# Start-up modulation columns: the last block's contraction divided between TensorE and VectorE, with the normalised-x products moved earlier in VectorE's order

A Trainium2 kernel in raw Bass, reviewed for correctness before it was run.

## The reference

~~~python
import jax
import jax.numpy as jnp
from jax import lax
import numpy as np
D_MODEL = 1024
BATCH = 1
SEQ = 256
DEPTH = 2
D_FF = 2816
RWKV_HEADS = 8
RWKV_HEAD_DIM = 64
RWKV_WIDTH = RWKV_HEADS * RWKV_HEAD_DIM
RWKV_DECAY_RANK = 32
RWKV_A_RANK = 32
RWKV_GATE_RANK = 96
MLSTM_HEADS = 4
MLSTM_HEAD_DIM = 128
MLSTM_WIDTH = MLSTM_HEADS * MLSTM_HEAD_DIM
MLSTM_CONV = 4
MLSTM_CHUNK = 128
RWKV_COLS = 3 * RWKV_WIDTH + RWKV_DECAY_RANK + RWKV_A_RANK + RWKV_GATE_RANK
MLSTM_COLS = 4 * MLSTM_WIDTH + 2 * MLSTM_HEADS
GATE_COLS = 2 * D_MODEL
N_IN = RWKV_COLS + MLSTM_COLS + GATE_COLS
RMS_EPS = 1e-6
RWKV_GN_EPS = 64e-5
MLSTM_NORM_EPS = 1e-5
L2_EPS = 1e-12
kernel_name = 'hybrid_rwkv7_mlstm_macaron_adaln'
def rms_norm(x, g):
    xf = x.astype(jnp.float32)
    y = xf * lax.rsqrt(jnp.mean(xf * xf, axis=-1, keepdims=True) + RMS_EPS)
    return (y * g.astype(jnp.float32)).astype(x.dtype)
def modulate(h, shift, scale):
    return h * (1 + scale[:, None, :]) + shift[:, None, :]
def swiglu(h, w_in, w_out):
    gate, up = jnp.split(h @ w_in, 2, axis=-1)
    return (jax.nn.silu(gate) * up) @ w_out
def head_norm(y, eps):
    mu = jnp.mean(y, axis=-1, keepdims=True)
    yc = y - mu
    return yc * lax.rsqrt(jnp.mean(yc * yc, axis=-1, keepdims=True) + eps)
def causal_depthwise_conv(x, w, b):
    width, chans = w.shape
    y = lax.conv_general_dilated(x, w[:, None, :], window_strides=(1,), padding=[(width - 1, 0)],
                                 dimension_numbers=('NWC', 'WIO', 'NWC'), feature_group_count=chans)
    return y + b
def rwkv7_recurrence(r, w, k, v, a, b):
    bsz, _, heads, n = r.shape
    def step(s, inp):
        r_t, w_t, k_t, v_t, a_t, b_t = inp
        sa = jnp.einsum('bhvk,bhk->bhv', s, a_t)
        s = s * w_t[:, :, None, :] + sa[..., None] * b_t[:, :, None, :] + v_t[..., None] * k_t[:, :, None, :]
        return s, jnp.einsum('bhvk,bhk->bhv', s, r_t)
    xs = tuple(jnp.moveaxis(t, 1, 0) for t in (r, w, k, v, a, b))
    s0 = jnp.zeros((bsz, heads, n, n), jnp.float32)
    _, y = lax.scan(step, s0, xs)
    return jnp.moveaxis(y, 0, 1)
def rwkv7_branch(p, mu, w0, w_up, a0, a_up, g_up, k_k, k_a, r_k, ln_g, ln_b):
    bsz, t_len, _ = p.shape
    hd = (bsz, t_len, RWKV_HEADS, RWKV_HEAD_DIM)
    pf = p.astype(jnp.float32)
    prev = jnp.pad(pf, ((0, 0), (1, 0), (0, 0)))[:, :-1]
    pf = pf + (prev - pf) * mu
    o1 = RWKV_WIDTH
    o4 = 3 * o1 + RWKV_DECAY_RANK
    o5 = o4 + RWKV_A_RANK
    r, k, v, w_lo, a_lo, g_lo = jnp.split(pf, [o1, 2 * o1, 3 * o1, o4, o5], axis=-1)
    w = w0 + jnp.tanh(w_lo) @ w_up
    w = -jax.nn.softplus(-w) - 0.5
    decay = jnp.exp(-jnp.exp(w))
    a = jax.nn.sigmoid(a0 + a_lo @ a_up)
    g = jax.nn.sigmoid(g_lo) @ g_up
    kk = (k * k_k).reshape(hd)
    kk = kk / jnp.maximum(jnp.sqrt(jnp.sum(kk * kk, axis=-1, keepdims=True)), L2_EPS)
    k = k * (1 + (a - 1) * k_a)
    r, k, v, decay, a = (t.reshape(hd) for t in (r, k, v, decay, a))
    y = rwkv7_recurrence(r, decay, k, v, -kk, kk * a)
    y = head_norm(y, RWKV_GN_EPS).reshape(bsz, t_len, RWKV_WIDTH) * ln_g + ln_b
    bonus = (jnp.sum(r * k * r_k, axis=-1, keepdims=True) * v).reshape(bsz, t_len, RWKV_WIDTH)
    return (y + bonus) * g
def mlstm_branch(p, conv_w, conv_b, gate_b, ln_g):
    bsz, t_len, _ = p.shape
    nh, dh, blk = MLSTM_HEADS, MLSTM_HEAD_DIM, MLSTM_CHUNK
    nc = t_len // blk
    wd = MLSTM_WIDTH
    pf = p.astype(jnp.float32)
    qk, v, o, gates = jnp.split(pf, [2 * wd, 3 * wd, 4 * wd], axis=-1)
    qk = jax.nn.silu(causal_depthwise_conv(qk, conv_w.astype(jnp.float32), conv_b))
    q, k = jnp.split(qk, 2, axis=-1)
    i_pre, f_pre = jnp.split(gates + gate_b, 2, axis=-1)
    def chunks(t):
        t = t.reshape((bsz, nc, blk, nh) + t.shape[3:])
        return jnp.moveaxis(t, 3, 1)
    q = chunks(q.reshape(bsz, t_len, nh, dh)) * dh ** -0.5
    k = chunks(k.reshape(bsz, t_len, nh, dh))
    v = chunks(v.reshape(bsz, t_len, nh, dh))
    log_i = chunks(i_pre)
    log_f = jax.nn.log_sigmoid(chunks(f_pre))
    b = jnp.cumsum(log_f, axis=-1)
    b_end = b[..., -1]
    causal = jnp.tril(jnp.ones((blk, blk), dtype=bool))
    d = jnp.where(causal, b[..., :, None] - b[..., None, :] + log_i[..., None, :], -jnp.inf)
    g_end = b_end[..., None] - b + log_i
    def step(carry, inp):
        c_st, n_st, m_st = carry
        k_c, v_c, g_c, be = inp
        m_new = jnp.maximum(be + m_st, jnp.max(g_c, axis=-1))
        keep = jnp.exp(be + m_st - m_new)
        wgt = jnp.exp(g_c - m_new[..., None])
        c_new = keep[..., None, None] * c_st + jnp.einsum('bhl,bhld,bhle->bhde', wgt, k_c, v_c)
        n_new = keep[..., None] * n_st + jnp.einsum('bhl,bhld->bhd', wgt, k_c)
        return (c_new, n_new, m_new), (c_st, n_st, m_st)
    init = (jnp.zeros((bsz, nh, dh, dh), jnp.float32), jnp.zeros((bsz, nh, dh), jnp.float32),
            jnp.full((bsz, nh), -jnp.inf, jnp.float32))
    xs = (jnp.moveaxis(k, 2, 0), jnp.moveaxis(v, 2, 0), jnp.moveaxis(g_end, 2, 0), jnp.moveaxis(b_end, 2, 0))
    _, (c_prev, n_prev, m_prev) = lax.scan(step, init, xs)
    c_prev = jnp.moveaxis(c_prev, 0, 2)
    n_prev = jnp.moveaxis(n_prev, 0, 2)
    m_prev = jnp.moveaxis(m_prev, 0, 2)
    m_inter = b + m_prev[..., None]
    m_t = jnp.maximum(m_inter, jnp.max(d, axis=-1))
    scores = jnp.einsum('bhcld,bhcsd->bhcls', q, k) * jnp.exp(d - m_t[..., None])
    inter = jnp.exp(m_inter - m_t)
    num = jnp.einsum('bhcls,bhcse->bhcle', scores, v) + inter[..., None] * jnp.einsum('bhcld,bhcde->bhcle', q, c_prev)
    den = jnp.sum(scores, axis=-1) + inter * jnp.einsum('bhcld,bhcd->bhcl', q, n_prev)
    h = num / jnp.maximum(jnp.abs(den), jnp.exp(-m_t))[..., None]
    h = jnp.moveaxis(h, 1, 3).reshape(bsz, t_len, nh, dh)
    h = head_norm(h, MLSTM_NORM_EPS).reshape(bsz, t_len, wd) * ln_g
    return jax.nn.sigmoid(o) * h
def token_mixer(h, w_in, rwkv_mu, rwkv_w0, rwkv_w_up, rwkv_a0, rwkv_a_up, rwkv_g_up, rwkv_k_k, rwkv_k_a,
                rwkv_r_k, rwkv_ln_g, rwkv_ln_b, mlstm_conv_w, mlstm_conv_b, mlstm_gate_b, mlstm_ln_g,
                branch_w_rwkv, branch_w_mlstm, w_out):
    p = h @ w_in
    p_r, p_m, p_g = jnp.split(p, [RWKV_COLS, RWKV_COLS + MLSTM_COLS], axis=-1)
    y_r = rwkv7_branch(p_r, rwkv_mu, rwkv_w0, rwkv_w_up, rwkv_a0, rwkv_a_up, rwkv_g_up, rwkv_k_k, rwkv_k_a,
                       rwkv_r_k, rwkv_ln_g, rwkv_ln_b) @ branch_w_rwkv
    y_m = mlstm_branch(p_m, mlstm_conv_w, mlstm_conv_b, mlstm_gate_b, mlstm_ln_g) @ branch_w_mlstm
    g_r, g_m = jnp.split(jax.nn.sigmoid(p_g.astype(jnp.float32)), 2, axis=-1)
    return ((g_r * y_r + g_m * y_m) @ w_out).astype(h.dtype)
def setup_inputs(seed: int = 0) -> dict:
    key = jax.random.key(seed)
    ks = jax.random.split(key, 32)
    f32 = jnp.float32
    def nrm(k, shape, scale):
        return jax.random.normal(k, shape, f32) * scale
    dm, w, mw = D_MODEL, RWKV_WIDTH, MLSTM_WIDTH
    return {
        'x': nrm(ks[0], (BATCH, SEQ, dm), 1.0),
        'c': nrm(ks[1], (BATCH, dm), 1.0),
        'ada_w': nrm(ks[2], (DEPTH, dm, 9 * dm), 0.1 * dm ** -0.5),
        'ada_b': nrm(ks[3], (DEPTH, 9 * dm), 0.02),
        'norm_g': 1.0 + nrm(ks[4], (DEPTH, 3, dm), 0.02),
        'ffn_w_in': nrm(ks[5], (DEPTH, 2, dm, 2 * D_FF), dm ** -0.5),
        'ffn_w_out': nrm(ks[6], (DEPTH, 2, D_FF, dm), D_FF ** -0.5),
        'mix_w_in': nrm(ks[7], (DEPTH, dm, N_IN), dm ** -0.5),
        'rwkv_mu': jax.random.uniform(ks[8], (DEPTH, RWKV_COLS), f32, 0.1, 0.9),
        'rwkv_w0': jnp.linspace(-6.0, -1.0, w, dtype=f32)[None, :] + nrm(ks[9], (DEPTH, w), 0.1),
        'rwkv_w_up': nrm(ks[10], (DEPTH, RWKV_DECAY_RANK, w), 0.1 * RWKV_DECAY_RANK ** -0.5),
        'rwkv_a0': nrm(ks[11], (DEPTH, w), 0.1),
        'rwkv_a_up': nrm(ks[12], (DEPTH, RWKV_A_RANK, w), 0.5 * RWKV_A_RANK ** -0.5),
        'rwkv_g_up': nrm(ks[13], (DEPTH, RWKV_GATE_RANK, w), RWKV_GATE_RANK ** -0.5),
        'rwkv_k_k': 0.85 + nrm(ks[14], (DEPTH, w), 0.02),
        'rwkv_k_a': 1.0 + nrm(ks[15], (DEPTH, w), 0.02),
        'rwkv_r_k': nrm(ks[16], (DEPTH, RWKV_HEADS, RWKV_HEAD_DIM), 0.1),
        'rwkv_ln_g': 1.0 + nrm(ks[17], (DEPTH, w), 0.02),
        'rwkv_ln_b': nrm(ks[18], (DEPTH, w), 0.02),
        'mlstm_conv_w': nrm(ks[19], (DEPTH, MLSTM_CONV, 2 * mw), MLSTM_CONV ** -0.5),
        'mlstm_conv_b': nrm(ks[20], (DEPTH, 2 * mw), 0.02),
        'mlstm_gate_b': jnp.concatenate([
            nrm(ks[21], (DEPTH, MLSTM_HEADS), 0.1),
            jnp.linspace(3.0, 6.0, MLSTM_HEADS, dtype=f32)[None, :] + nrm(ks[22], (DEPTH, MLSTM_HEADS), 0.1)],
            axis=-1),
        'mlstm_ln_g': 1.0 + nrm(ks[23], (DEPTH, mw), 0.02),
        'branch_w_rwkv': nrm(ks[24], (DEPTH, w, dm), w ** -0.5),
        'branch_w_mlstm': nrm(ks[25], (DEPTH, mw, dm), mw ** -0.5),
        'mix_w_out': nrm(ks[26], (DEPTH, dm, dm), dm ** -0.5),
        'final_g': 1.0 + nrm(ks[27], (dm,), 0.02),
    }
def reference(x, c, ada_w, ada_b, norm_g, ffn_w_in, ffn_w_out, mix_w_in, rwkv_mu, rwkv_w0, rwkv_w_up,
              rwkv_a0, rwkv_a_up, rwkv_g_up, rwkv_k_k, rwkv_k_a, rwkv_r_k, rwkv_ln_g, rwkv_ln_b,
              mlstm_conv_w, mlstm_conv_b, mlstm_gate_b, mlstm_ln_g, branch_w_rwkv, branch_w_mlstm,
              mix_w_out, final_g):
    cond = jax.nn.silu(c)
    for l in range(DEPTH):
        mod = cond @ ada_w[l] + ada_b[l]
        sh0, sc0, gt0, sh1, sc1, gt1, sh2, sc2, gt2 = jnp.split(mod, 9, axis=-1)
        h = modulate(rms_norm(x, norm_g[l, 0]), sh0, sc0)
        x = x + (0.5 * (1 + gt0))[:, None, :] * swiglu(h, ffn_w_in[l, 0], ffn_w_out[l, 0])
        h = modulate(rms_norm(x, norm_g[l, 1]), sh1, sc1)
        x = x + (1 + gt1)[:, None, :] * token_mixer(
            h, mix_w_in[l], rwkv_mu[l], rwkv_w0[l], rwkv_w_up[l], rwkv_a0[l], rwkv_a_up[l], rwkv_g_up[l],
            rwkv_k_k[l], rwkv_k_a[l], rwkv_r_k[l], rwkv_ln_g[l], rwkv_ln_b[l], mlstm_conv_w[l], mlstm_conv_b[l],
            mlstm_gate_b[l], mlstm_ln_g[l], branch_w_rwkv[l], branch_w_mlstm[l], mix_w_out[l])
        h = modulate(rms_norm(x, norm_g[l, 2]), sh2, sc2)
        x = x + (0.5 * (1 + gt2))[:, None, :] * swiglu(h, ffn_w_in[l, 1], ffn_w_out[l, 1])
    return rms_norm(x, final_g)
_drawn_inputs = setup_inputs
def setup_inputs(seed=0):
    import zlib
    import numpy as np
    out = dict(_drawn_inputs(seed))
    spreads = {}
    factors = {'rwkv_w_up': 8.0,
     'rwkv_a0': 3.052,
     'rwkv_k_k': 8.0,
     'rwkv_k_a': 6.574,
     'rwkv_ln_g': 7.608,
     'rwkv_ln_b': 7.234,
     'mlstm_conv_b': 8.0,
     'mlstm_ln_g': 7.039,
     'final_g': 3.113}
    for name, (base, spread) in spreads.items():
        noise = np.random.default_rng([zlib.crc32(name.encode()), seed]).standard_normal(out[name].shape)
        drawn = base * np.exp(spread * noise) if base else spread * noise
        out[name] = jnp.asarray(drawn.astype(out[name].dtype))
    for name, factor in factors.items():
        out[name] = (out[name] * factor).astype(out[name].dtype)
    return out
~~~

## The kernel before

This version passed the check below.

Parts that the change does not touch are left out, as marked.

~~~python
from contextlib import ExitStack
import numpy as np
import concourse.bass as bass
from concourse import mybir
F32 = mybir.dt.float32
ALU = mybir.AluOpType
ACT = mybir.ActivationFunctionType
AXX = mybir.AxisListType.X
P = 128
D = 1024
KT = D // P
T = 256
TT = T // P
DEPTH = 2
FF = 2816
NC = FF // P
SLOTS = 4
SLOT = 3 * D
ROUNDS = NC // SLOTS
TAIL = NC - ROUNDS * SLOTS
RW = 512
NH = 4
C_WA = 3 * RW
C_G = C_WA + 64
C_Q = C_G + 96
C_K = C_Q + 512
C_V = C_K + 512
C_O = C_V + 512
C_IF = C_O + 512
C_GR = C_IF + 8
C_GM = C_GR + D
PROJ = [
# ... lines 33 to 43 left out
WIDE = [max(at + w for _, w, at in block) for block in PROJ]
N_PROJ = len(PROJ)
U_GATES = NC + N_PROJ
U_BRANCH = U_GATES + KT
U_OUT = U_BRANCH + 4
N_MIX = N_PROJ + KT + 4 + 4
USES = NC + N_MIX + NC
FILL = [3] * NC + [len(b) for b in PROJ] + [2] * KT + [1] * 4 + [1] * 4 + [3] * NC
HELD_FROM, HELD_TO = NC + 4, U_BRANCH + 2
def ring_slots():
    slots, last, held, had = [], [-SLOTS + s for s in range(SLOTS)], [], []
    for u in range(DEPTH * USES):
        if u % USES == HELD_FROM:
            held.append(min(range(SLOTS), key=lambda s: last[s]))
            had.append(last[held[-1]])
        withheld = held[-1] if HELD_FROM <= u % USES < HELD_TO else None
        slot = min((s for s in range(SLOTS) if s != withheld), key=lambda s: last[s])
        slots.append((slot, last[slot]))
        last[slot] = u
    return slots, held, had
RING, HELD, HELD_BEFORE = ring_slots()
GATE_PLACES = (("num", 36), ("heads", 4), ("masks 0 a", 8), ("masks 0 b", 4), ("inverse 0 p", 2), ("inverse 0 a", 2), ("inverse 0 b", 2),
               ("inverse 0 c", 2), ("uz 0", 2), ("y 0 a", 5), ("y 0 b", 4), ("y 0 c", 2), ("next", 3),
               ("masks 1 a", 8), ("masks 1 b", 4), ("inverse 1 p", 2), ("inverse 1 a", 5), ("inverse 1 b", 2),
               ("inverse 1 c", 4), ("uz 1", 2), ("y 1 a", 5), ("y 1 b", 4), ("y 1 c", 2), ("tail", 14))
GATE_BANK = (2, 3, 6, 7, 6, 7, 6, 7)
def gate_steps(place):
    first = 0
    for name, n in GATE_PLACES:
        if name == place:
            return range(first, first + n)
        first += n
BLOCK = 512
UNITS = 2
def ada_blocks(l, half):
    if half == 0:
        return [(l, 2 * D + n * BLOCK) for n in range(4 if l else 0, 12)]
    return [(l, 8 * D + n * BLOCK) for n in range(2)] + [(l + 1, n * BLOCK) for n in range(8) if l + 1 < DEPTH]
ADA_FIRST, ADA_END = 2, 20
def units_of_chunk(l, half, c):
    n, over = UNITS * len(ada_blocks(l, half)), ADA_END - ADA_FIRST
    done = [n * min(max(i - ADA_FIRST, 0), over) // over for i in (c, c + 1)]
    return range(*done)
def seven(l, half, c):
    return c >= 2
SEVEN_BEFORE = {}
for _l in range(DEPTH):
    for _half in range(2):
        for _c in range(NC):
            SEVEN_BEFORE[_l, _half, _c] = sum(seven(*at) for at in SEVEN_BEFORE)
ADA_BEFORE = {}
for _l in range(DEPTH):
    for _half in range(2):
        ADA_BEFORE[_l, _half] = 4 + sum(len(ada_blocks(l, h)) for l in range(DEPTH) for h in range(2)
                                        if (l, h) < (_l, _half))
DECAY = float(np.exp(-0.5))
RMS_EPS = 1e-6
GN_EPS = 64e-5
ML_EPS = 1e-5
L2_EPS = 1e-12
NEG = -1e30
R_ADA, R_NORM, ROWS_A = 0, 72, 96
RB_MU, RB_MUWA, RB_MUG, RB_W0, RB_A0, RB_KK, RB_KA, RB_RK, RB_LNG, RB_LNB = 0, 12, 13, 14, 18, 22, 26, 30, 34, 38
RB_CW, RB_CB, RB_MLG, RB_BI, ROWS_B = 42, 74, 82, 86, 87
N_PARAM_DMAS = 20
class Steps:
    def __init__(self, name, numbers, sem):
        self.name, self.sem = name, sem
        self.known = numbers.get(name)
        self.numbers = numbers
# ... lines 114 to 116 left out
    def step(self, label=None, layer=None):
        self.count += 1
        if label is not None:
            key = (self.layer if layer is None else layer, label)
            assert key not in self.labels, key
            self.labels[key] = self.count
        return self.sem, 1
# ... lines 124 to 131 left out
def trunk(nc, numbers, x_in, c_in, ada_w, ada_b, norm_g, ffn_w_in, ffn_w_out, mix_w_in, rwkv_mu, rwkv_w0,
          rwkv_w_up, rwkv_a0, rwkv_a_up, rwkv_g_up, rwkv_k_k, rwkv_k_a, rwkv_r_k, rwkv_ln_g, rwkv_ln_b,
          conv_w, conv_b, gate_b, mlstm_ln_g, branch_r, branch_m, w_out, final_g, out):
    with ExitStack() as ctx:
        def sb(name, shape):
            return ctx.enter_context(nc.sbuf_tensor(name, shape, F32))
        def sem(name):
            return ctx.enter_context(nc.semaphore(name))
# ... lines 140 to 144 left out
        xn = sb("xn", [P, TT, D])
        hT = sb("hT", [P, KT, T])
        ring = sb("ring", [P, SLOTS, SLOT])
        ada_stage = sb("ada_stage", [P, 2, 4, BLOCK])
        ada_acc = sb("ada_acc", [P, 2, BLOCK])
        ada_turn = sb("ada_turn", [P, BLOCK])
        ada_red = sb("ada_red", [P, 12, 16])
        mod = sb("mod", [P, 72])
        mod_next = sb("mod_next", [P, 32])
        gate_c = sb("gate_c", [P, KT])
        shift_c = sb("shift_c", [P, KT])
        scale_c = sb("scale_c", [P, KT])
        cond = sb("cond", [P, KT])
        final_c = sb("final_c", [P, KT])
        ahead_c = sb("ahead_c", [P, 2])
        rs = sb("rs", [P, T])
        rstd = sb("rstd", [P, TT])
        rows_c = sb("rows_c", [8, P])
# ... lines 163 to 171 left out
        headsum = sb("headsum", [P, P])
        spread = sb("spread", [P, 32])
        ident2 = sb("ident2", [P, 64])
        mask_t = sb("mask_t", [P, 4, 64])
# ... lines 176 to 249 left out
        ps = ctx.enter_context(nc.psum_tensor("ps", [P, 8, 512], F32))
# ... lines 251 to 272 left out
        PE = Steps("pe_done", numbers, sem("pe_done"))
        DV = Steps("dve_done", numbers, sem("dve_done"))
        AC = Steps("act_done", numbers, sem("act_done"))
        PO = Steps("pool_done", numbers, sem("pool_done"))
# ... lines 277 to 295 left out
        def _(sp):
# ... lines 297 to 313 left out
            for u in range(2, 8):
                sp.dma_start(ada_first[:, u - 2], ada_rows(0, u // UNITS * BLOCK, u % UNITS))\
                  .then_inc(first_full[u - 2], 16)
            for l in range(DEPTH):
                ll = bass.ds(l, 1)
# ... lines 319 to 429 left out
        def _(ac):
# ... lines 431 to 445 left out
            def modulated(l, name):
                for k in (0, 1, 2, 4, 6):
                    ac.wait_ge(*DV.at(l, f"normed {name} {max(k, k // 2 * 2 + (k > 1))}"))
                    act(hT[:, k, :], hT[:, k, :], ACT.Identity, f"hT {name} {k}",
                        scale=scale_c[:, k:k + 1], bias=shift_c[:, k:k + 1])
# ... lines 451 to 477 left out
            nc.scalar.preload_act_table_set("natural_log_exp_and_others")
            def params_of(l, first=0, end=N_PARAM_DMAS):
                def rows(src):
                    return src.rearrange("a (r p) -> (a r) p", p=P)
# ... lines 482 to 522 left out
            for l in range(DEPTH):
# ... lines 524 to 528 left out
                modulated(l, "half 0")
                def raw_tiles(first, bank, label):
                    ac.wait_ge(*PE.at(l, label))
                    act(raw[:, first:first + 2, 1:T + 1], duo(bank), ACT.Copy, label)
                def conv_tiles(first, bank, label):
                    ac.wait_ge(*PE.at(l, label))
                    act(conv_in[:, first:first + 2, 3:T + 3], duo(bank), ACT.Copy, label)
# ... lines 536 to 573 left out
                R = rows_m[0:4]
# ... lines 575 to 695 left out
        def _(dv):
            V = nc.vector
# ... lines 698 to 702 left out
            def ada_unit(u, sums, stage, full):
                dv.wait_ge(*full)
                dst = ada_acc[:, u // UNITS % 2, :]
                for k in range(4):
                    n, kk_ = 4 * sums + k, 4 * (u % UNITS) + k
                    if kk_ == 0:
                        V.tensor_scalar(dst, stage[:, 0, :], cond[:, 0:1], None, ALU.mult).then_inc(ada_done, 1)
                    else:
                        dv.wait_ge(ada_done, n)
# ... lines 712 to 733 left out
            def modulated(l, name):
                dv.wait_ge(*AC.at(l, f"rs {name}"))
                for k in range(2):
                    free(V.tensor_tensor(hT[:, k, :], x[:, k, :], rs[:, :], ALU.mult), f"normed {name} {k}")
# ... lines 738 to 769 left out
            def ffn(l, half, before):
                for c in range(NC):
# ... lines 772 to 803 left out
                    if c == 0:
                        token_sums(*before)
                    if not seven(l, half, c):
                        weight_sums(l, half, c + 2)
                    ada_of_chunk(l, half, c)
                    if c == NC - 2:
                        dv.wait_ge(*PE.at(l, f"ada {half}"))
                        if half == 0:
                            if l:
                                free(V.tensor_tensor(mod[:, 16:32], mod_next[:, 16:32], par_a[:, R_ADA + 16:R_ADA + 32],
                                                     ALU.add))
                            first = 32 if l else 16
                            link(l, V.tensor_tensor(mod[:, first:64], ps[:, 7, 0:64 - first],
                                                    par_a[:, R_ADA + first:R_ADA + 64], ALU.add))
                            factors(l, "half 0", 16, 24, 0.5, R_NORM + 8)
                        else:
# ... lines 820 to 822 left out
                            if l + 1 == DEPTH:
                                dv.wait_ge(*PE.at(l, "final column"))
                                link(l, V.tensor_copy(final_c[:, :], ps[:, 6, 128:136]))
                                free(V.tensor_tensor(final_diag, ident[:, :].unsqueeze(1).broadcast_to([P, KT, P]),
                                                     final_c[:, :].unsqueeze(2).broadcast_to([P, KT, P]),
                                                     ALU.mult), "final diagonals")
                            else:
# ... lines 830 to 832 left out
            def token_sums(l, name):
                dv.wait_ge(*PO.at(None, "constants"))
                x11, x12, x21, x22 = (hT[:, k:k + 4, t:t + P] for k in (0, 4) for t in (0, P))
                t1, t2, t3, t4 = (t_sums[:, n] for n in range(4))
                for k in (0, 1, 2, 4, 6):
                    dv.wait_ge(*AC.at(l, f"hT {name} {k}"))
                dv.wait_ge(*DV.at(l, f"hT {name} 7"))
                done = t_sums_done(l, name)
                V.tensor_tensor(t1, x12, x11, ALU.subtract).then_inc(t_summed, 1)
# ... lines 842 to 846 left out
            def weight_sums(l, half, c):
                if c >= NC or not seven(l, half, c):
                    return
                use, done = half * (NC + N_MIX) + c, 4 * SEVEN_BEFORE[l, half, c]
# ... lines 851 to 866 left out
                free(V.tensor_tensor(shift_c[:, :], sums[:, 0:8], par_a[:, R_ADA:R_ADA + 8], ALU.add))
                free(V.tensor_tensor(scaled[:, :, T], sums[:, 0:8], par_a[:, R_ADA:R_ADA + 8], ALU.add))
                link(l, V.tensor_tensor(scale_c[:, :], sums[:, 8:16], par_a[:, R_ADA + 8:R_ADA + 16], ALU.add))
                link(l, V.scalar_tensor_tensor(scale_c[:, :], scale_c[:, :], 1.0, par_a[:, R_NORM:R_NORM + 8],
                                               ALU.add, ALU.mult), f"factors {name}")
            def head_sums(l, y4, groups, size, sqv, name):
                mean, var = stat[:, 0, 0:groups], stat[:, 1, 0:groups]
                for t in range(2):
                    free(V.tensor_reduce(view(mean, 2, groups // 2)[:, t, :], y4[:, t], AXX, ALU.add))
                dv.wait_ge(*DV.last(l))
                link(l, V.tensor_scalar(mean, mean, 1.0 / size, None, ALU.mult))
                link(l, V.tensor_tensor(y4, y4, per_head(mean, groups, size), ALU.subtract))
                link(l, V.tensor_tensor(sqv, y4, y4, ALU.mult))
                for t in range(2):
                    free(V.tensor_reduce(view(var, 2, groups // 2)[:, t, :], sqv[:, t], AXX, ALU.add),
                         name + " variance" if t else None)
            def head_scaled(l, y4, groups, size, name):
                var = stat[:, 1, 0:groups]
                dv.wait_ge(*AC.at(l, name + " deviation"))
                link(l, V.reciprocal(var, var))
                link(l, V.tensor_tensor(y4, y4, per_head(var, groups, size), ALU.mult), name + " normed")
            def per_head(a, groups, size):
                return view(a, 2, groups // 2).unsqueeze(3).broadcast_to([P, 2, groups // 2, size])
            dv.wait_ge(*AC.at(None, "cond"))
            for u, stage, full in ((0, ada_stage[:, 0], ada_full[0]), (1, ada_stage[:, 1], ada_full[1]),
                                   (4, ada_first[:, 2], first_full[2]), (5, ada_first[:, 3], first_full[3])):
                sums = u if u < 2 else u - 2
                ada_unit(u, sums, stage, (full, 16))
                if u % UNITS:
                    ada_block(u, sums, u // UNITS, f"ada {u // UNITS}")
            link(None, V.memset(stat[:, :, :], 0.0))
            params(None, "params next", 7)
            dv.wait_ge(*AC.at(None, "rs start"))
            for k in range(2):
                free(V.tensor_tensor(hT[:, k, :], x[:, k, :], rs[:, :], ALU.mult), f"normed start {k}")
            for b in range(1, 4):
                two = slice(2 * b, 2 * b + 2)
                free(V.tensor_tensor(hT[:, two, :], x[:, two, :], rs[:, :].unsqueeze(1).broadcast_to([P, 2, T]),
                                     ALU.mult), f"normed start {2 * b + 1}")
            dv.wait_ge(*PE.at(None, "ada"))
            first_factors(None, ps[:, 5, 0:16], "start")
            for k in (3, 5, 7):
                free(V.tensor_scalar(hT[:, k, :], hT[:, k, :], scale_c[:, k:k + 1], shift_c[:, k:k + 1],
                                     ALU.mult, ALU.add), f"hT start {k}")
            for l in range(DEPTH):
                DV.layer = l
                ffn(l, 0, (l - 1, "half 1") if l else (None, "start"))
                residual(l, "half 0")
                squares(l, "half 0")
                modulated(l, "half 0")
                dv.wait_ge(*PO.at(None, "constants"))
                dv.wait_ge(*PE.at(l, "proj 0"))
                for i, bank in ((0, 4), (1, 7)):
                    ahead(l, "half 0", i, bank, raw[:, i, 1:T + 1])
                dv.wait_ge(*DV.last())
                for i in range(2):
                    free(V.tensor_scalar(raw[:, i, 1:T + 1], raw[:, i, 1:T + 1], ahead_c[:, i:i + 1], None, ALU.add),
                         f"proj 0" if i else None)
                dv.wait_ge(*DV.last())
                link(l, V.memset(conv_in[:, :, 0:3], 0.0))
                sets = layer_sets[l]
                def shift(cur, prev, mu, dst, label, scratch):
                    link(l, V.tensor_tensor(scratch, prev, cur, ALU.subtract))
                    link(l, V.scalar_tensor_tensor(dst, scratch, mu, cur, ALU.mult, ALU.add), label)
                def shifted(first, label=None):
                    if label is not None:
                        dv.wait_ge(*AC.at(l, label))
                    for i in (first, first + 1):
                        shift(raw[:, i, 1:T + 1], raw[:, i, 0:T], par_b[:, RB_MU + i:RB_MU + i + 1],
                              raw[:, i, 1:T + 1], f"shifted {i}", shift_tmp[:, i % 2, :])
                def gate_rows():
                    dv.wait_ge(*AC.at(l, "ln f"))
                    link(l, V.scalar_tensor_tensor(R[:, lf, :], R[:, fp, :], 0.0, R[:, fa, :], ALU.min, ALU.subtract))
                    for c in range(2):
                        w = slice(c * P, c * P + P)
                        link(l, V.tensor_tensor_scan(R[:, en, w], ones[0:4, w], R[:, lf, w], 0.0, ALU.mult, ALU.add))
                    link(l, V.tensor_tensor(R[:, c_, :], R[:, li, :], R[:, en, :], ALU.subtract))
# ... lines 944 to 952 left out
                def prep_first(g):
                    pair = slice(2 * g, 2 * g + 2)
                    bonus = sets[g][3][:, 0]
                    dv.wait_ge(*AC.at(l, f"sigmoids {g}"))
# ... lines 957 to 976 left out
                def prep_last(g):
                    ar, bt, kt, hats = sets[g]
                    pair = slice(2 * g, 2 * g + 2)
                    r_, k_, v_ = (raw[:, 4 * n + 2 * g:4 * n + 2 * g + 2, 1:T + 1] for n in range(3))
                    dv.wait_ge(*PE.at(l, f"bonus {g}"))
# ... lines 982 to 991 left out
                    def by_chunk(a):
                        return a.rearrange("p q (c n) -> p (q c) n", n=64)
                    chunk_end = pend[:, g, :].unsqueeze(2).broadcast_to([P, 8, 64])
                    free(V.tensor_tensor(bt[:, :, :], aa[:, :, :], d_neg[:, :, :], ALU.mult))
                    link(l, V.tensor_tensor(kt[:, :, :], kp[:, :, :], d_neg[:, :, :], ALU.mult))
# ... lines 997 to 999 left out
                    link(l, V.tensor_tensor(by_chunk(hats[:, 1]), by_chunk(kt), chunk_end, ALU.mult), f"prep {g}")
                def convolved(first, label):
                    dv.wait_ge(*AC.at(l, label))
                    for i in (first, first + 1):
                        def tap(w):
                            return par_b[:, RB_CW + 8 * w + i:RB_CW + 8 * w + i + 1]
# ... lines 1006 to 1013 left out
                R = rows_m[0:4]
# ... lines 1015 to 1048 left out
                for c in range(2):
                    dv.wait_ge(*PE.at(l, f"scores {c}"))
                    free(V.scalar_tensor_tensor(e_t[:, 4 * c:4 * c + 4, :], quad(4 + c), scale,
                                                e_t[:, 4 * c:4 * c + 4, :], ALU.mult, ALU.mult), f"weights {c}")
                dv.wait_ge(*PE.at(l, "inter spread"))
                free(V.scalar_tensor_tensor(q_in[:, :, :], quad(7), scale, qk[:, 0:4, P:T], ALU.mult, ALU.mult),
                     "q_in")
# ... lines 1056 to 1185 left out
                for j in range(4):
                    two = slice(2 * j, 2 * j + 2)
                    part = branch_gates[:, two, 0, :]
                    dv.wait_ge(*PE.at(l, f"branch r {j}"))
                    link(l, V.tensor_tensor(part, part, duo(4 + j), ALU.mult))
                    link(l, V.tensor_tensor(merged[:, two, :], part, branch_gates[:, two, 1, :], ALU.add), f"merge {j}")
                    if j == 1:
                        free(V.tensor_tensor(t1, m12, m11, ALU.subtract), "out t1")
# ... lines 1194 to 1200 left out
                for p in range(3):
                    both = view(ps[:, 2 * p:2 * p + 2, :].rearrange("p a b -> p (a b)"), 8, P)
                    dv.wait_ge(*PE.at(l, f"out {p}"))
                    dv.wait_ge(*AC.at(l, f"out first {p}"))
                    if p:
                        dv.wait_ge(*DV.at(l, f"x mixer {p - 1}"))
                    link(l, V.tensor_tensor(parts[:, 0:2, :], parts[:, 7:8, :].broadcast_to([P, 2, P]),
                                            both[:, 1:5:3, :], ALU.add), f"out parts {p}")
                    link(l, V.tensor_tensor(parts[:, 2:4, :], parts[:, 1:2, :].broadcast_to([P, 2, P]),
                                            both[:, 2:6:3, :], ALU.add))
                    free(V.tensor_tensor(parts[:, 4:7:2, :], parts[:, 2:4, :], both[:, 3:7:3, :], ALU.add))
# ... lines 1212 to 1225 left out
            for b in range(4):
                residual_part(DEPTH - 1, "half 1", b)
                for n in ((), (), (1,), (2, 3))[b]:
                    dv.wait_ge(*AC.at("end", f"squares {n}"))
                    dv.wait_ge(*DV.last())
                    free(V.tensor_tensor(hT[:, 0:2, :], hT[:, 0:2, :], hT[:, 2 * n:2 * n + 2, :], ALU.add),
                         "end squares" if n == 3 else None)
            DV.layer = "end"
# ... lines 1234 to 1241 left out
        def _(pe):
            def mm(out_, lhsT, rhs, start=True, stop=True, **kw):
                return nc.tensor.matmul(out_, lhsT, rhs, start=start, stop=stop, **kw)
            def turn(out_, in_):
                n = in_.shape[0]
                return nc.tensor.transpose(out_, in_, ident[0:n, 0:n])
            def first_squares():
                for k in range(KT):
                    if k % 2 == 0:
                        pe.wait_ge(*AC.at(None, f"squares start {k // 2}"))
                    last = mm(ps[:, 6, 0:T], ones[:, 0:P], hT[:, k, :], start=(k == 0), stop=(k == KT - 1))
                last.then_inc(*PE.step("sum start"))
            def ahead(l, name, w0, w1):
                pe.wait_ge(*DV.at(l, f"factors {name}"))
                for n, w in enumerate((w0, w1)):
                    for k in range(KT):
                        if n == 0:
                            pe.wait_ge(*AC.at(l, f"scaled {name} {k}"))
                        if n and k == KT // 2:
                            pe.wait_ge(*DV.at(l, f"squares {name}"))
                            for j in range(2):
                                last = mm(ps[:, 6, 0:T], ones[:, 0:P], hT[:, j, :], start=(j == 0), stop=(j == 1))
                            last.then_inc(*PE.step(f"sum {name}", l))
                        last = mm(ps[:, (4, 7)[n], 0:T + 1], w(k), scaled[:, k, :], start=(k == 0),
                                  stop=(k == KT - 1))
                        if n == k == 0:
                            last.then_inc(slot_free, 1)
                return last
            def hT_ready(l, name, k):
                pe.wait_ge(*(AC if k in (0, 1, 2, 4, 6) else DV).at(l, f"hT {name} {k}"))
            def ada_columns(bank, at, first, blocks, label):
                red = ada_red[:, first:first + blocks, :].rearrange("p a (b c) -> p (a b) c", c=4)
                for b in range(4):
                    last = mm(ps[32 * b:32 * b + 32, bank, at:at + 4 * blocks], spread[:, :], red[:, :, b])
                last.then_inc(*PE.step(label))
            def params(label, bank):
                turn(ps[:, bank, 128:128 + ROWS_A], rows_a[0:ROWS_A, :])
                turn(ps[:, bank, 256:256 + ROWS_B], rows_b[0:ROWS_B, :]).then_inc(*PE.step(label))
            def ffn(l, half, name, before):
                use0 = half * (NC + N_MIX)
                n0 = (2 * l + half) * NC
                def up(c):
                    w = view(ring[:, slot_of(l, use0 + c), 0:2048], 8, 2, P)
                    pe.wait_ge(*landed(l, use0 + c))
                    if n0 + c >= 2:
                        pe.wait_ge(hid_ready, n0 + c - 1)
                    if c == 0 and before[1] != "start":
                        ahead(*before, lambda k: w[:, k, 0, :], lambda k: w[:, k, 1, :]).then_inc(gu_ready, 1)
                        return
                    if seven(l, half, c):
                        up_of_seven(c, w)
                        return
                    for g in range(2):
                        for k in range(KT):
                            if c == (before[1] != "start") and g == 0:
                                hT_ready(*before, k)
                            last = mm(duo(base(c))[:, g, :], w[:, k, g, :], hT[:, k, :], start=(k == 0),
                                      stop=(k == KT - 1))
                    last.then_inc(gu_ready, 1)
                def up_of_seven(c, w):
                    x11, x12, x21, x22 = (lambda j, k=k, t=t: hT[:, k + j, t:t + P] for k in (0, 4) for t in (0, P))
                    a11, a12, a21, a22 = (lambda j, k=k, g=g: w[:, k + j, g, :] for g in range(2) for k in (0, 4))
                    t1, t2, t3, t4 = (lambda j, n=n: t_sums[:, n, j, :] for n in range(4))
                    s1, s2, s3, s4 = (lambda j, n=n: w_sums[:, c % 2, n, j, :] for n in range(4))
# ... lines 1306 to 1324 left out
                def last_sums():
                    pe.wait_ge(hid_ready, n0 + NC - 1)
                    blocks = len(ada_blocks(l, half))
                    pe.wait_ge(*DV.at(l, f"ada {half} {blocks - 1}"))
                    ada_columns(7, 0, 0, blocks, f"ada {half}")
                    if half and l + 1 < DEPTH:
                        pe.wait_ge(params_full, 16 * N_PARAM_DMAS * (l + 2))
                        params("params next", 6)
                    if half and l + 1 == DEPTH:
                        pe.wait_ge(g_full, 16)
                        turn(ps[:, 6, 128:136], rows_c[:, :]).then_inc(*PE.step("final column"))
                def down(c):
                    w = view(ring[:, slot_of(l, use0 + c), 2048:3072], 8, P)
                    pe.wait_ge(hid_ready, n0 + c + 1)
                    for k in range(KT):
                        last = mm(duo(k // 2)[:, k % 2, :], w[:, k, :], hid[:, c % 2, :],
                                  start=(c == 0 and k % 2 == 0), stop=(c == NC - 1), skip_group_check=True)
                        if c == NC - 1 and k % 2:
                            last.then_inc(*PE.step(f"Y {name} {k // 2}"))
                    if c < NC - 1:
                        last.then_inc(slot_free, 1)
                up(0)
                up(1)
                down(0)
                for c in range(1, NC):
                    if c + 1 < NC:
                        up(c + 1)
                    down(c)
            pe.wait_ge(c_full, 16)
            pe.wait_ge(*PO.at(None, "ident"))
            turn(ps[:, 4, 0:8], rows_c[:, :]).then_inc(*PE.step("c columns"))
            pe.wait_ge(x_full, 16)
            pe.wait_ge(*PO.at(None, "spread"))
            for t in range(TT):
                for k in range(KT):
                    last = turn(quad(2 * t + k // 4)[:, k % 4, :], xn[:, t, k * P:k * P + P])
                    if k % 4 == 3:
                        last.then_inc(*PE.step(f"x turned {t} {k // 4}"))
            first_squares()
            def ada_row(n):
                for k in range(KT):
                    if k % 4 == 0:
                        pe.wait_ge(first_full[4 * n + k // 4], 16)
                    last = mm(ps[0:1, n, :], cond[:, k:k + 1], ada_first[:, 4 * n + k // 4, k % 4, :],
                              start=(k == 0), stop=(k == KT - 1))
                last.then_inc(*PE.step(f"row {n}"))
            def row_columns(n, at):
                pe.wait_ge(*AC.at(None, f"row {n}"))
                for i in range(4):
                    last = mm(ps[:, 5, at + i:at + i + 1], xn[0:1, n, i * P:i * P + P], ident[0:1, 0:1])
                return last
            pe.wait_ge(*AC.at(None, "cond"))
            pe.wait_ge(*AC.at(None, "x 0 1"))
            ada_row(0)
            pe.wait_ge(params_full, 16 * N_PARAM_DMAS)
            params("params next", 7)
            row_columns(0, 4)
            pe.wait_ge(*DV.at(None, "ada 0"))
            ada_columns(5, 0, 0, 1, "ada 0")
            ada_row(1)
            pe.wait_ge(*DV.at(None, "ada 2"))
            ada_columns(5, 8, 2, 1, "ada 2")
            row_columns(1, 12).then_inc(*PE.step("ada"))
            for l in range(DEPTH):
                PE.layer = l
                ffn(l, 0, "half 0", (l - 1, "half 1") if l else (None, "start"))
                pe.wait_ge(*PO.at(None, "constants"))
                owed = [False]
                def block_of(b):
                    use = NC + b
                    pe.wait_ge(*landed(l, use))
                    return view(ring[:, slot_of(l, use), 0:8 * WIDE[b]], 8, WIDE[b])
                def product(out_, w, cols, tokens=None, after=False):
                    for k in range(KT):
                        if after:
                            hT_ready(l, "half 0", k)
                        if tokens is None:
                            last = mm(out_, w[:, k, cols], hT[:, k, :], start=(k == 0), stop=(k == KT - 1))
                        else:
                            last = mm(out_, hT[:, k, tokens], w[:, k, cols], start=(k == 0), stop=(k == KT - 1))
                        if k == 0 and owed[0]:
                            last.then_inc(slot_free, 1)
                            owed[0] = False
                    return last
                def tile(bank, n, w, at, rows=P, label=None):
                    last = product(ps[0:rows, bank, n * 256:n * 256 + 256], w, slice(at, at + rows))
                    if label is not None:
                        last.then_inc(*PE.step(label))
                def gates(place):
                    for s in gate_steps(place):
                        ct, half, k = s // 16, s // 8 % 2, s % 8
                        use = U_GATES + ct
                        if s % 16 == 0:
# ... lines 1418 to 1420 left out
                        w = view(ring[:, slot_of(l, use), half * 1024:half * 1024 + 1024], 8, P)
                        last = mm(duo(GATE_BANK[ct])[:, half, :], w[:, k, :], hT[:, k, :], start=(k == 0),
                                  stop=(k == KT - 1))
                        if owed[0]:
                            last.then_inc(slot_free, 1)
                            owed[0] = False
                        if s % 16 == 15:
                            last.then_inc(*PE.step(f"gates {ct}"))
                            owed[0] = True
                def r_up(g):
                    for q in range(2):
                        p = 2 * g + q
                        for n, rows in enumerate((slice(0, 32), slice(32, 64))):
                            last = mm(duo(6 + n)[:, q, :], up_wa[rows, p * P:p * P + P], low_wa[rows, :])
                            if q and n == 0:
# ... lines 1436 to 1445 left out
                R = rows_m[0:4]
                def head_rows(h):
                    return ident[0:4, h:h + 1].broadcast_to([4, P])
                sets = layer_sets[l]
                w = block_of(0)
                ahead(l, "half 0", lambda k: w[:, k, 0:P], lambda k: w[:, k, P:2 * P]).then_inc(*PE.step("proj 0"))
                last = product(ps[:, 0, 0:256], w, slice(256, 384), after=True)
                owed[0] = True
                w = block_of(1)
                tile(1, 0, w, 0, rows=100)
                tile(1, 1, w, 128, rows=96, label="low rank")
                tile(0, 1, w, 224, label="k 0")
                owed[0] = True
                pe.wait_ge(*AC.at(l, "low rank w"))
                mm(ps[0:4, 5, 0:256], ident[64:68, 64:68], raw_wa[64:68, 1:T + 1])
# ... lines 1461 to 1465 left out
                tile(3, 0, w, 256)
                owed[0] = True
                pe.wait_ge(*AC.at(l, "tanh"))
                pe.wait_ge(*DV.at(l, "low rank shifted"))
# ... lines 1470 to 1477 left out
                tile(0, 1, w, 256, label="v 0")
                owed[0] = True
                w = block_of(4)
                pe.wait_ge(*AC.at(l, "low rank"))
# ... lines 1482 to 1543 left out
                for h in range(NH):
                    last = mm(quad(7)[:, h, :], head_rows(h), R[:, wi, P:T])
                last.then_inc(*PE.step("inter spread"))
                pe.wait_ge(*AC.at(l, "mk 1"))
                tile(1, 0, w, 128)
# ... lines 1549 to 1570 left out
                def turned_heads():
                    pe.wait_ge(*DV.at(l, "m normed"))
                    for h in range(NH):
                        for c in range(2):
# ... lines 1575 to 1577 left out
                for g in range(2):
# ... lines 1579 to 1666 left out
                    last.then_inc(*PE.step(f"qt {g}"))
                    def chunks_of(t, first, end):
                        for c in range(max(2 * t, first), min(2 * t + 2, end)):
                            yield c, chunks[c % 2]
# ... lines 1671 to 1724 left out
                def y_turned(b):
                    pe.wait_ge(*DV.at(l, f"r {b} normed"))
                    for p in (2 * b, 2 * b + 1):
                        for t in range(TT):
# ... lines 1729 to 1830 left out
_INS = ["x", "c", "ada_w", "ada_b", "norm_g", "ffn_w_in", "ffn_w_out", "mix_w_in", "rwkv_mu", "rwkv_w0",
# ... lines 1832 to 1834 left out
def kernel(**inputs):
# ... lines 1836 to 1839 left out
    for _ in range(2):
        nc = _bacc.Bacc("TRN2", target_bir_lowering=False, num_devices=1)
        args = [nc.dram_tensor(name, a.shape, mybir.dt.from_np(a.dtype), kind="ExternalInput").ap()
                for name, a in arrays.items()]
        args.append(nc.dram_tensor("out_dram", (1, T, D), F32, kind="ExternalOutput").ap())
# ... lines 1845 to 1848 left out
~~~

## The change

Before the first FFN, the kernel forms four 512-column blocks of `cond @ ada_w`; two run on VectorE and two as one-row matmuls on TensorE. The change shortens TensorE's second row to `ROW_TILES = 5` contraction tiles and gives VectorE tiles 5 to 7 of that block, which it reduces into `ada_red[:, 3]`. `ada_columns` gains a `start` argument so that VectorE's part is added in PSUM to the columns that `row_columns(1, 12)` has placed there. The `normed start` products move up behind block 0 to fill VectorE's wait for later weights.

~~~diff
--- before.py
+++ after.py
@@ -79,8 +79,9 @@
     if half == 0:
         return [(l, 2 * D + n * BLOCK) for n in range(4 if l else 0, 12)]
     return [(l, 8 * D + n * BLOCK) for n in range(2)] + [(l + 1, n * BLOCK) for n in range(8) if l + 1 < DEPTH]
 ADA_FIRST, ADA_END = 2, 20
+ROW_TILES = 5
 def units_of_chunk(l, half, c):
     n, over = UNITS * len(ada_blocks(l, half)), ADA_END - ADA_FIRST
     done = [n * min(max(i - ADA_FIRST, 0), over) // over for i in (c, c + 1)]
     return range(*done)
@@ -893,17 +894,29 @@
                 sums = u if u < 2 else u - 2
                 ada_unit(u, sums, stage, (full, 16))
                 if u % UNITS:
                     ada_block(u, sums, u // UNITS, f"ada {u // UNITS}")
+                if u == 1:
+                    dv.wait_ge(*AC.at(None, "rs start"))
+                    for k in range(2):
+                        free(V.tensor_tensor(hT[:, k, :], x[:, k, :], rs[:, :], ALU.mult), f"normed start {k}")
+                    for b in range(1, 4):
+                        two = slice(2 * b, 2 * b + 2)
+                        free(V.tensor_tensor(hT[:, two, :], x[:, two, :],
+                                             rs[:, :].unsqueeze(1).broadcast_to([P, 2, T]), ALU.mult),
+                             f"normed start {2 * b + 1}")
+            dv.wait_ge(first_full[5], 16)
+            for k in range(ROW_TILES, KT):
+                tile = ada_first[:, 5, k - 4, :]
+                if k == ROW_TILES:
+                    link(None, V.tensor_scalar(ada_acc[:, 1, :], tile, cond[:, k:k + 1], None, ALU.mult))
+                else:
+                    link(None, V.scalar_tensor_tensor(ada_acc[:, 1, :], tile, cond[:, k:k + 1], ada_acc[:, 1, :],
+                                                      ALU.mult, ALU.add))
+            link(None, V.transpose(ada_turn[:, :], ada_acc[:, 1, :]))
+            free(V.tensor_reduce(ada_red[:, 3, :], view(ada_turn[:, :], 16, 32), AXX, ALU.add), "ada 3")
             link(None, V.memset(stat[:, :, :], 0.0))
             params(None, "params next", 7)
-            dv.wait_ge(*AC.at(None, "rs start"))
-            for k in range(2):
-                free(V.tensor_tensor(hT[:, k, :], x[:, k, :], rs[:, :], ALU.mult), f"normed start {k}")
-            for b in range(1, 4):
-                two = slice(2 * b, 2 * b + 2)
-                free(V.tensor_tensor(hT[:, two, :], x[:, two, :], rs[:, :].unsqueeze(1).broadcast_to([P, 2, T]),
-                                     ALU.mult), f"normed start {2 * b + 1}")
             dv.wait_ge(*PE.at(None, "ada"))
             first_factors(None, ps[:, 5, 0:16], "start")
             for k in (3, 5, 7):
                 free(V.tensor_scalar(hT[:, k, :], hT[:, k, :], scale_c[:, k:k + 1], shift_c[:, k:k + 1],
@@ -1268,12 +1281,13 @@
                             last.then_inc(slot_free, 1)
                 return last
             def hT_ready(l, name, k):
                 pe.wait_ge(*(AC if k in (0, 1, 2, 4, 6) else DV).at(l, f"hT {name} {k}"))
-            def ada_columns(bank, at, first, blocks, label):
+            def ada_columns(bank, at, first, blocks, label, start=True):
                 red = ada_red[:, first:first + blocks, :].rearrange("p a (b c) -> p (a b) c", c=4)
                 for b in range(4):
-                    last = mm(ps[32 * b:32 * b + 32, bank, at:at + 4 * blocks], spread[:, :], red[:, :, b])
+                    last = mm(ps[32 * b:32 * b + 32, bank, at:at + 4 * blocks], spread[:, :], red[:, :, b],
+                              start=start, skip_group_check=not start)
                 last.then_inc(*PE.step(label))
             def params(label, bank):
                 turn(ps[:, bank, 128:128 + ROWS_A], rows_a[0:ROWS_A, :])
                 turn(ps[:, bank, 256:256 + ROWS_B], rows_b[0:ROWS_B, :]).then_inc(*PE.step(label))
@@ -1360,32 +1374,34 @@
                     last = turn(quad(2 * t + k // 4)[:, k % 4, :], xn[:, t, k * P:k * P + P])
                     if k % 4 == 3:
                         last.then_inc(*PE.step(f"x turned {t} {k // 4}"))
             first_squares()
-            def ada_row(n):
-                for k in range(KT):
+            def ada_row(n, tiles):
+                for k in range(tiles):
                     if k % 4 == 0:
                         pe.wait_ge(first_full[4 * n + k // 4], 16)
                     last = mm(ps[0:1, n, :], cond[:, k:k + 1], ada_first[:, 4 * n + k // 4, k % 4, :],
-                              start=(k == 0), stop=(k == KT - 1))
+                              start=(k == 0), stop=(k == tiles - 1))
                 last.then_inc(*PE.step(f"row {n}"))
             def row_columns(n, at):
                 pe.wait_ge(*AC.at(None, f"row {n}"))
                 for i in range(4):
                     last = mm(ps[:, 5, at + i:at + i + 1], xn[0:1, n, i * P:i * P + P], ident[0:1, 0:1])
                 return last
             pe.wait_ge(*AC.at(None, "cond"))
             pe.wait_ge(*AC.at(None, "x 0 1"))
-            ada_row(0)
+            ada_row(0, KT)
             pe.wait_ge(params_full, 16 * N_PARAM_DMAS)
             params("params next", 7)
             row_columns(0, 4)
             pe.wait_ge(*DV.at(None, "ada 0"))
             ada_columns(5, 0, 0, 1, "ada 0")
-            ada_row(1)
+            ada_row(1, ROW_TILES)
             pe.wait_ge(*DV.at(None, "ada 2"))
             ada_columns(5, 8, 2, 1, "ada 2")
-            row_columns(1, 12).then_inc(*PE.step("ada"))
+            row_columns(1, 12)
+            pe.wait_ge(*DV.at(None, "ada 3"))
+            ada_columns(5, 12, 3, 1, "ada", start=False)
             for l in range(DEPTH):
                 PE.layer = l
                 ffn(l, 0, "half 0", (l - 1, "half 1") if l else (None, "start"))
                 pe.wait_ge(*PO.at(None, "constants"))
~~~

## The check

The check is the build for the chip, then a run in the instruction-level simulator with its race detector on. The run must end, and the outputs must be finite and agree with the reference within bounds. The ways it can end:

A. it passes
B. a data race: two accesses to the same memory (SBUF, PSUM or DRAM) that nothing orders, a PSUM bank conflict among them
C. a semaphore race: a wait that different increments can meet, or an increment or clear that is not ordered with a wait and can change what the wait sees
D. deadlock or hang: instructions wait on each other for ever, whether the build finds the cycle, the simulator stops, or the run times out
E. NaN or inf turns up in an output or on the way
F. wrong values: finite, but they differ from the reference by more than the check allows
G. a read of memory that was never written or still holds another tile's data, or an access out of bounds
H. the build refuses the kernel: no space, an operand or instruction that the hardware rules do not allow, or a check of the builder such as low-precision accumulation
I. the chip stops the program with an error

## The review, before the run

**Division of the contraction.** `ada_row(1, ROW_TILES)` reads `ada_first[:, 4]` tiles 0 to 3 and `ada_first[:, 5]` tile 0, so k = 0..4. VectorE reads `ada_first[:, 5, k - 4, :]` for k = 5, 6, 7. All eight tiles are covered once. PE waits on `first_full[5]` at k = 4, and VectorE has its own `dv.wait_ge(first_full[5], 16)`. Safe.

**VectorE buffers.** Start-up units 0, 1, 4 and 5 use `ada_acc[:, 0]`, so `ada_acc[:, 1]` is free. Each accumulation step goes through `link`, which the surrounding code uses as increment plus wait. The first `link` also covers block 2's reduction out of `ada_turn`, since the count is cumulative. `ada_done` is untouched, so later thresholds hold. `ada_red[:, 3]` is read by PE before `ada`, and VectorE waits for `ada` before the FFN rewrites `ada_red`. Safe.

**Order and deadlock.** VectorE now waits for `rs start` after emitting `ada 0`. That needs PE's `sum start`, issued before PE waits for any VectorE `ada` label. PE's later waits for `ada 0`, `ada 2` and `ada 3` follow VectorE's emission order. The visible code shows no cycle. The `hT` overwrite still sits behind `rs start`.

**Semaphore counts.** `ada` moved from `row_columns` to the last matmul of `ada_columns`, which is still PE's last start-up write to bank 5. Labels are counted afresh at each build. `ada 3` is a new key.

**Aliasing.** The declaration of `ada_first` is not shown. A later writer ordered only by `row 1` could race VectorE's new reads, but anything behind `ada` is safe.

**PSUM bank 5, columns 12 to 15: the least trustworthy place.** The new call is `ada_columns(5, 12, 3, 1, "ada", start=False)`. It must add to what `row_columns(1, 12)` left. That function issues four matmuls, `mm(ps[:, 5, at + i:at + i + 1], ...)`, each with the default `start=True`.

The Trainium skill's PSUM page says that a starting matmul clears the written-bits of the whole 2 KiB bank in every quadrant it writes, leaving the data alone. It then sets only the bits of its own columns.

The output spans 128 partitions, so all four quadrants are affected:
- i = 0 sets column 12.
- i = 1 clears the bank's bits and sets column 13.
- i = 2 clears them and sets column 14.
- i = 3 clears them and sets column 15.

When the non-starting matmuls arrive, only column 15 has its bit set. Column 15 accumulates; columns 12, 13 and 14 are overwritten by VectorE's share alone, losing k = 0..4. `skip_group_check=not start` also silences the group check.

The passing code confirms the whole-bank rule. `down` starts only at `k % 2 == 0` and relies on that start to make the bank's other half overwrite. Previously nothing accumulated in bank 5 during start-up, so repeated starts were harmless.

**Size of the error.** Columns 12 to 14 are scale tiles 4 to 6 of `ps[:, 5, 0:16]`, which feed `scale_c`. The lost part sums 640 terms of weight deviation 0.1/32 times silu(c) of about 0.6 rms. That is about 25.3 × 0.0031 × 0.6 ≈ 0.047, against a factor 1 + scale near 1. Three eighths of layer 0's first FFN input is off by about 5 %, giving roughly 1 % on x after the residual. Both layers carry this onward. It is finite and far above fp32 rounding. Only a loose bound would let it through.

**NaN or unwritten reads.** None: every column is written, and overwriting stores finite data.

A: 6 %, B: 3 %, C: 1 %, D: 2 %, E: 0.5 %, F: 86 %, G: 0.5 %, H: 0.5 %, I: 0.5 %.

Forecast: F

## The result

The version gave wrong values.

~~~text
output 0 (1, 256, 1024): relative error 2.913e-02 (under 2e-2 is asked for); farthest at (0, 0, 374): 0.6798158288002014 for 1.6056873798370361
~~~

## The repair

A later version passed the same check. Against the failing version:

~~~diff
--- before.py
+++ after.py
@@ -1379,19 +1379,20 @@
                 for k in range(tiles):
                     if k % 4 == 0:
                         pe.wait_ge(first_full[4 * n + k // 4], 16)
                     last = mm(ps[0:1, n, :], cond[:, k:k + 1], ada_first[:, 4 * n + k // 4, k % 4, :],
                               start=(k == 0), stop=(k == tiles - 1))
                 last.then_inc(*PE.step(f"row {n}"))
             def row_columns(n, at):
                 pe.wait_ge(*AC.at(None, f"row {n}"))
                 for i in range(4):
-                    last = mm(ps[:, 5, at + i:at + i + 1], xn[0:1, n, i * P:i * P + P], ident[0:1, 0:1])
+                    last = mm(ps[:, 5, at + i:at + i + 1], xn[0:1, n, i * P:i * P + P], ident[0:1, 0:1],
+                              start=(i == 0), skip_group_check=True)
                 return last
             pe.wait_ge(*AC.at(None, "cond"))
             pe.wait_ge(*AC.at(None, "x 0 1"))
             ada_row(0, KT)
             pe.wait_ge(params_full, 16 * N_PARAM_DMAS)
             params("params next", 7)
             row_columns(0, 4)
             pe.wait_ge(*DV.at(None, "ada 0"))
             ada_columns(5, 0, 0, 1, "ada 0")
~~~

## Why

**The fault.** Two pieces of code together cause it. The change adds VectorE's share of block 3 in PSUM with `ada_columns(5, 12, 3, 1, "ada", start=False)`. That needs the written-bits of columns 12 to 15 of bank 5 to be set in every quadrant. The partial sum there comes from `row_columns(1, 12)`, whose four matmuls `mm(ps[:, 5, at + i:at + i + 1], xn[0:1, n, i * P:i * P + P], ident[0:1, 0:1])` each take the default `start=True`.

A starting matmul clears the bits of the whole bank in the quadrants it writes, keeps the data, and sets only the bits of its own columns. The outputs cover 128 partitions, so all four quadrants are affected:

- i = 0 writes column 12 and sets its bit.
- i = 1 clears the bank's bits, then sets column 13.
- i = 2 clears them, then sets column 14.
- i = 3 clears them, then sets column 15.

All four columns hold the right partial sum over k = 0..4, but only column 15 still has its bit. The four matmuls of `ada_columns`, one per quadrant, then add in column 15 and overwrite in columns 12, 13 and 14. There only tiles k = 5..7 remain, and five of the eight contraction tiles are lost.

Block 3 holds modulation columns 1536 to 2047, the second half of the scale. Columns 12 to 14 of `ps[:, 5, 0:16]` are therefore scale tiles 4 to 6, features 512 to 895 of layer 0's first FFN input. `scale_c` is finite but wrong there. The FFN matmuls mix these features into all outputs, so the farthest element can lie at feature 374, outside the damaged range. The check reported a relative error of 2.913e-02 where less than 2e-2 is asked.

Before the change every start-up write to these columns was a fresh value and nothing was added to it later, so the repeated starts were harmless.

**The repair.** The line `start=(i == 0), skip_group_check=True)` in `row_columns` removes the fault. The matmul at i = 0 clears the bank's bits once. The matmuls at i = 1, 2 and 3 find their own columns' bits clear, so they overwrite and set them. All four bits are then set when `ada_columns` arrives with `start=False`, and all four columns accumulate.

This is a cure, since the values now agree with the reference. The cure lies in the `start` argument; `skip_group_check=True`, by its name, only quiets the group check. The same edit reaches `row_columns(0, 4)`, which had no fault because nothing is added to columns 4 to 7; it stays correct because i = 0 clears the bank's bits and i = 1, 2 and 3 then overwrite. The repair touches neither the split at `ROW_TILES`, nor VectorE's three tiles, nor the moved `normed start` products, and these stand as written in the passing version.

**Not settled.** No run shows the bank's contents, so the per-column account rests on the written-bit rule and on the repair. Whether the repaired calls would pass without `skip_group_check=True` was not run. The message does not say which of 0.6798 and 1.6057 is the kernel's value.

## On a chip

The fault would do harm on a chip too: by the Trainium skill's PSUM page, trn2 silicon clears the bits over the whole bank in the quadrants written, and a later non-starting matmul then overwrites the earlier sum without raising an error. The scale columns would be wrong there as well, and only a comparison with a reference would show it. No chip run is shown.

## The review in hindsight

The review was right in letter and cause. The deciding step was to follow the four trips of `row_columns(1, 12)` against the bank-wide clear and conclude that "only column 15 has its bit set" when the `start=False` matmuls arrive. Using `down`, which starts only at `k % 2 == 0`, as evidence from passing code for the same rule was sound support.

There is one real flaw, in the size of the error. The review stops at "roughly 1 % on x" after the first residual and says "Only a loose bound would let it through". The bound turned out to be 2e-2, so that intermediate figure alone did not place the result above it. The final error was 2.9 %, and the growth through the later stages was asserted in "Both layers carry this onward" rather than estimated.

## What to carry to other kernels

When a matmul with `start=False` is added behind existing writes, check the start flag of every earlier matmul into the same PSUM bank and quadrants, not only of those into the same columns. Several small writes with `start=True` side by side in one bank and the same quadrants leave all their data but only the last one's written-bits, which is harmless until something accumulates on them. Where neighbouring columns are to overwrite on cleared bits instead, check that the one starting matmul is issued before the others, that it writes every quadrant they write, that the columns are disjoint, and that nothing sets their bits in between. A `skip_group_check` on the accumulating call means that these bits have to be traced by hand.
